# A change to a kernel

A Trainium2 kernel in raw Bass. Each change is traced through the code before it is run; then its result is given, and at the end why.

## The inputs

From the reference program:

~~~python
D_MODEL = 1024
BATCH = 1
SEQ = 256
DEPTH = 2
GRID_W = 64
CTX_LEN = 256
N_MOD = 9
SC_WIDTH = 512
SC_KSIZE = 3
ML_HEADS = 4
ML_DQK = 128
ML_DV = 256
ML_CHUNK = 64
ML_QK_W = ML_HEADS * ML_DQK
ML_V_W = ML_HEADS * ML_DV
DA_HEADS = 4
DA_HALF = 64
DA_DV = 2 * DA_HALF
DA_QK_W = DA_HEADS * 2 * DA_HALF
DA_V_W = DA_HEADS * DA_DV
Q_BLOCK = 128
ROPE_BASE = 10000.0
FFN_HIDDEN = 2816
ALPHA = (2 * DEPTH) ** 0.25
BETA = (8 * DEPTH) ** -0.25
LN_EPS = 1e-5
kernel_name = 'hybrid_conv_mlstm_diffattn_prefix_block'
_drawn_inputs = setup_inputs
def setup_inputs(seed: int = 0) -> dict:
    key = jax.random.key(seed)
    ks = iter(jax.random.split(key, 32))
    def nrm(shape, s):
        return jax.random.normal(next(ks), shape, jnp.float32) * s
    n_in = sum(mixer_split_sizes())
    f_off = 3 * SC_WIDTH + 2 * ML_QK_W + 2 * ML_V_W + 2 * ML_HEADS
    forget_bias = jnp.tile(jnp.linspace(3.0, 6.0, ML_HEADS, dtype=jnp.float32), 2)
    return {
        'x': nrm((BATCH, SEQ, D_MODEL), 1.0),
        'c': nrm((BATCH, D_MODEL), 1.0),
        'ctx': nrm((BATCH, CTX_LEN, D_MODEL), 1.0),
        'c_ctx': nrm((D_MODEL,), 1.0),
        'w_ada': nrm((DEPTH, D_MODEL, N_MOD * D_MODEL), 0.5 * D_MODEL ** -0.5),
        'b_ada': nrm((DEPTH, N_MOD * D_MODEL), 0.02),
        'ln_g': 1.0 + nrm((DEPTH, 3, D_MODEL), 0.02),
        'ln_b': nrm((DEPTH, 3, D_MODEL), 0.02),
        'ffn1_up': nrm((DEPTH, D_MODEL, 2 * FFN_HIDDEN), D_MODEL ** -0.5),
        'ffn1_down': nrm((DEPTH, FFN_HIDDEN, D_MODEL), BETA * FFN_HIDDEN ** -0.5),
        'ffn2_up': nrm((DEPTH, D_MODEL, 2 * FFN_HIDDEN), D_MODEL ** -0.5),
        'ffn2_down': nrm((DEPTH, FFN_HIDDEN, D_MODEL), BETA * FFN_HIDDEN ** -0.5),
        'w_in': nrm((DEPTH, D_MODEL, n_in), D_MODEL ** -0.5),
        'b_in': nrm((DEPTH, n_in), 0.02).at[:, f_off:f_off + 2 * ML_HEADS].add(forget_bias),
        'conv_w': nrm((DEPTH, SC_KSIZE, SC_WIDTH), SC_KSIZE ** -0.5),
        'w_sc': nrm((DEPTH, SC_WIDTH, D_MODEL), BETA * SC_WIDTH ** -0.5),
        'w_ml': nrm((DEPTH, ML_V_W, D_MODEL), BETA * ML_V_W ** -0.5),
        'w_da': nrm((DEPTH, DA_V_W, D_MODEL), BETA * DA_V_W ** -0.5),
        'w_o': nrm((DEPTH, D_MODEL, D_MODEL), BETA * D_MODEL ** -0.5),
        'lam_q1': nrm((DEPTH, DA_HALF), 0.1),
        'lam_k1': nrm((DEPTH, DA_HALF), 0.1),
        'lam_q2': nrm((DEPTH, DA_HALF), 0.1),
        'lam_k2': nrm((DEPTH, DA_HALF), 0.1),
        'da_norm_g': 1.0 + nrm((DEPTH, DA_DV), 0.02),
    }
def setup_inputs(seed=0):
    import zlib
    import numpy as np
    out = dict(_drawn_inputs(seed))
    spreads = {}
    factors = {'lam_q1': 3.371, 'lam_k1': 8.0, 'lam_q2': 8.0, 'lam_k2': 8.0, 'da_norm_g': 45.346}
    for name, (base, spread) in spreads.items():
        noise = np.random.default_rng([zlib.crc32(name.encode()), seed]).standard_normal(out[name].shape)
        drawn = base * np.exp(spread * noise) if base else spread * noise
        out[name] = jnp.asarray(drawn.astype(out[name].dtype))
    for name, factor in factors.items():
        out[name] = (out[name] * factor).astype(out[name].dtype)
    return out
~~~

## The kernel

This version passes the check below. Parts that the changes do not touch are left out, as marked.

~~~python
import math
import numpy as np
import concourse.bass as bass
from concourse import mybir
F32 = mybir.dt.float32
F32R = mybir.dt.float32r
ACT = mybir.ActivationFunctionType
ALU = mybir.AluOpType
AXX = mybir.AxisListType.X
P = 128
D = 1024
KD = D // P
SEG = 256
TOK = 2 * SEG
TT = TOK // P
DEPTH = 2
FH = 2816
KF = FH // P
# ... lines 19 to 23 left out
DA_HALF = 64
ALPHA = (2 * DEPTH) ** 0.25
EPS = 1e-5
# ... lines 27 to 32 stand in the diff
CH_UP, CH_DOWN, CH_PROJ, CH_WO = 2 * KF, 4 * KD, 48, KD
BLOCK = 4 * P
ADA_BLOCKS = N_MOD * D // BLOCK
SEC = {"sb": 0, "cg": 4, "sx": 8, "mq": 12, "mk": 16, "mv": 20, "mo": 28,
       "dq": 36, "dk": 40, "dv": 44, "gs": 48, "gm": 56, "gd": 64}
ADA_OF = {(0, "up0"): 4, (0, "down0"): 13, (0, "up1"): 16, (1, "up0"): 25, (1, "down0"): 34}
UP_BODIES, DOWN_BODIES = KF // 2, KD // 2
ADA_UP = UP_BODIES - 2
ADA_DOWN = {0: 3, 1: 2}
# ... lines 42 to 44 left out
NORMS = 3 * DEPTH
# ... lines 46 to 48 left out
ITEM = [[0], [1], [2, 3], [4, 5], [6, 7]]
ITEM_OF = [0, 1, 2, 2, 3, 3, 4, 4]
CTX, LAT = (0, slice(0, SEG)), (1, slice(SEG, TOK))
def is_wo(n):
    return n % 3 == 2
def seg_order(n):
    if n >= 5:
        return [LAT]
    return [LAT, CTX] if n == 4 else [CTX, LAT]
# ... lines 58 to 64 stand in the diff
def branches(n):
    return branch_index(n, KD - 1, len(seg_order(n)) - 1) + 1
def centre_index(n, k):
    return CENTRED_WO.index(k) if is_wo(n) else k
# ... lines 69 to 75 stand in the diff
    return before(n, branches)
def added_before(n):
    return before(n, lambda m: branches(m) - 1)
def segs_before(n):
    return before(n, lambda m: len(seg_order(m)))
def items_before(n, first):
    return before(n, lambda m: len(ITEM) * len(seg_order(m)), first)
# ... lines 83 to 87 left out
    return tile * P + (16 if tile >= 36 else 0)
def bias_at(layer, tile):
    if layer == 0:
# ... lines 91 to 103 stand in the diff
            ("dk", 1), ("sx", 3), ("sb", 3), ("mo", 0), ("mo", 1),
            ("mo", 2), ("mo", 3), ("dq", 2), ("dk", 2), ("dq", 3)]
    for h in range(HEADS):
# ... lines 107 to 119 left out
    order = list(order)
# ... lines 121 to 150 left out
    order = []
# ... lines 152 to 171 left out
GATE_CHUNKS = [[step for step in order if step[0] in GATE_KN] for order in GATE_ORDERS]
# ... lines 173 to 175 left out
PLANS, PROJ_R, PROJ_A, PROJ_D = zip(*(proj_plan(order) for order in ORDERS))
# ... lines 177 to 180 left out
PROJ_BANK = [n % (2 if n in BESIDE_ML else 4) for n in range(CH_PROJ)]
SCORE_ML = (6, 7, 2, 3)
NUMERATOR = ((6, 7), (2, 3))
def bases():
    out, r, a, d = {}, 0, 4, 4
    for layer in range(DEPTH):
        for name in ("up0", "down0", "proj", "gate", "wo", "up1", "down1"):
            out[layer, name] = (r, a, d)
            kind = name.rstrip("01")
            r += {"up": CH_UP, "down": CH_DOWN, "proj": PROJ_R[layer], "gate": 6 * KD, "wo": CH_WO}[kind]
            a += {"up": KF, "down": 0, "proj": PROJ_A[layer], "gate": 3 * KD, "wo": 0}[kind]
            d += {"up": KF, "down": branches(3 * layer + (1 if name == "down0" else 3)), "proj": PROJ_D[layer],
# ... lines 193 to 198 stand in the diff
    r = base + c
    if r < LATE:
        return r % RAW, 16 * (r // RAW + 1) + 16 * step // RAW * i, r - RAW + 1 + step * i
    slot = (r - LATE) % RAW_LATE
    before = LATE // RAW if slot < RAW else 0
    return (slot, 16 * (before + (r - LATE) // RAW_LATE + 1) + 16 * step // RAW_LATE * i,
# ... lines 205 to 217 left out
def build(nc, x, c, ctx, c_ctx, w_ada, b_ada, ln_g, ln_b, ffn1_up, ffn1_down, ffn2_up, ffn2_down,
# ... lines 219 to 221 left out
    def at(name, shape, dtype, offset=None):
        size = int(np.prod(shape[1:])) * 4
        if offset is None:
            offset = spot[0]
            spot[0] += (size + 31) // 32 * 32
        return nc.alloc_sbuf_tensor_at(name, shape, dtype, offset=offset)
    h = at("h", [P, KD, TOK], F32)
    u_hi = at("u_hi", [P, KD, TOK], F32R)
    u_lo = at("u_lo", [P, KD, TOK], F32R)
    raw = at("raw", [P, RAW, D], F32)
    w_hi = at("w_hi", [P, SPLIT, D], F32R)
    w_lo = at("w_lo", [P, SPLIT, D], F32R)
# ... lines 234 to 256 left out
    region = spot[0] = (spot[0] + P - 1) // P * P
# ... lines 258 to 260 left out
    KB = 1024
# ... lines 262 to 264 left out
    g_hi = at("g_hi", [P, KF, TOK], F32R, region)
    g_lo = at("g_lo", [P, KF, TOK], F32R, region + KF * TOK * 4)
# ... lines 267 to 297 left out
    wgt_t = at("wgt_t", [P, TOK], F32, region + 75 * KB)
    junk = at("junk", [P, P], F32, region + 77 * KB)
    z_sofar = [at(f"zp{i}", [P, TOK], F32, region + (56 + 2 * i) * KB) for i in range(4)]
    z_sofar += [at("zp4", [P, TOK], F32, region + 73 * KB), at("zp5", [P, TOK], F32, region + 77 * KB + KB // 2),
                scr[5], ada_acc1]
    gated = [scr[2], scr[3], scr[4], scr[0], scr[1]]
    z_hi = at("z_hi", [P, KD, TOK], F32R, region + 64 * KB)
    z_lo = at("z_lo", [P, KD, TOK], F32R, region + 80 * KB)
# ... lines 306 to 313 stand in the diff
        return 12 * layer + i + (4 if kind == "mo" else 0)
    def raw_tiles(slot, kt_n=KD):
# ... lines 316 to 326 stand in the diff
        sem(n) for n in ("const_in", "x_landed", "rows_in", "lam_landed", "gate_in", "wg_landed"))
    raw_in = [sem(f"raw_in{i}") for i in range(RAW_LATE)]
# ... lines 329 to 332 left out
    x_turned, hi_done, lo_done, chunk_used, evac_act, evac_dve = (
        sem(n) for n in ("x_turned", "hi_done", "lo_done", "chunk_used", "evac_act", "evac_dve"))
# ... lines 335 to 337 left out
    ada_mul, ada_turned, ada_totalled = (sem(n) for n in ("ada_mul", "ada_turned", "ada_totalled"))
    ln_pivot, ln_pivot_out, ln_cent, ln_sq, ln_added, ln_rest = (
        sem(n) for n in ("ln_pivot", "ln_pivot_out", "ln_cent", "ln_sq", "ln_added", "ln_rest"))
    ln_cols, ln_mean, ln_var, ln_std, ln_inverse, ln_spread, ln_xn, half_done = (
        sem(n) for n in ("ln_cols", "ln_mean", "ln_var", "ln_std", "ln_inverse", "ln_spread", "ln_xn", "half_done"))
# ... lines 343 to 360 left out
    def wait(eng, s, value):
        if isinstance(value, int) and value <= 0:
            return
        eng.wait_ge(s, value)
    def halves(t0):
        return [(0, slice(0, SEG)), (1, slice(SEG, TOK))] if t0 == 0 else [(1, slice(SEG, TOK))]
    def t0_of(layer, x_only=True):
# ... lines 368 to 373 left out
        layer, i = (n - 1) // 3, (n - 1) % 3
# ... lines 375 to 383 left out
        layer, i = (n - 1) // 3, (n - 1) % 3
# ... lines 385 to 408 left out
    def proj_done(layer, n):
        kind, i = NTH_PROJ[n]
        _, _, a, d = PLANS[layer][kind, i]
        _, a0, d0 = BASES[layer, "proj"]
# ... lines 413 to 416 left out
    def gate_free(layer, n):
# ... lines 418 to 420 left out
        _, a0, d0 = BASES[layer, "gate"]
# ... lines 422 to 426 left out
    for layer in range(DEPTH):
# ... lines 428 to 432 left out
    block = nc.Block()
    block.__enter__()
    @block.sync
    def _(sp):
# ... lines 437 to 448 left out
        def load(place, src, kt_n):
            slot, _, split_before = place
            wait(sp, lo_done, split_before)
            sp.dma_start(raw_tiles(slot, kt_n), src).then_inc(raw_in[slot], 16)
        def ada_load(stage2, block, j, layer, first_column):
            wait(sp, ada_mul, 16 * (block - 4) + 4 * j - 4)
# ... lines 455 to 458 left out
        def up(layer, f):
# ... lines 460 to 462 left out
            def body(i):
# ... lines 464 to 468 left out
                for q in range(4):
                    load(raw_place(base, q, i, 4), columns(src, q // 2 * P + q % 2 * FH, 2 * i * P), KD)
                    if has:
                        if isinstance(i, int) and q == 0:
                            sp.wait_ge(chunk_used, base + 1)
                        ada_load(ada_in_up, block - 2 + i, q, ada_layer, ada_column)
            body(0)
            if f == 0:
                wait(sp, chunk_used, BASES[layer, "up0"][0])
# ... lines 478 to 483 left out
        def down(layer, f):
            base = BASES[layer, f"down{f}"][0]
            src = downs[f][layer].rearrange("(k p) n -> p k n", p=P)
            block = ADA_OF.get((layer, f"down{f}"))
# ... lines 488 to 494 stand in the diff
                            sp.wait_ge(g_ready, KF * (2 * layer + f + 1))
                        ada_load(ada_in_down, block + i, q - 4, block // ADA_BLOCKS, BLOCK * (block % ADA_BLOCKS + i))
            for i in range(DOWN_BODIES):
                body(i)
        def mixer(layer):
            base = BASES[layer, "proj"][0]
# ... lines 501 to 507 left out
            if base == LATE:
                sp.wait_ge(lo_done, LATE)
# ... lines 510 to 524 left out
        for layer in range(DEPTH):
# ... lines 526 to 537 left out
    def _(pe):
# ... lines 539 to 542 left out
        def turn_x(tiles):
            pe.wait_ge(x_landed, 32)
            for d in tiles:
                if d >= 4:
                    pe.wait_ge(evac_act if d % 2 == 0 else evac_dve, (d - 4) // 2 + 1)
# ... lines 548 to 569 left out
        def ada_columns(block):
            pe.wait_ge(ada_mul, 16 * (block - 3))
            if isinstance(block, int) and block == 4:
                pe.wait_ge(ada_ev, 4)
            else:
                pe.wait_ge(ada_totalled, block - 4)
# ... lines 576 to 578 left out
            m.then_inc(ada_turned, 1)
        def chunk(r, slot, bank, parts, cols_of, first=True, last=True, ready=None, signal=chunk_used,
# ... lines 581 to 587 stand in the diff
                pe.matmul(ps[bank][:, cols_of], wh, a_hi, start=a, stop=False)
                pe.matmul(ps[bank][:, cols_of], wh, a_lo, start=False, stop=False)
                m = pe.matmul(ps[bank][:, cols_of], wl, a_hi, start=False, stop=b)
                if n == len(parts) - 1:
                    m.then_inc(signal, 1)
                if n == after_k:
                    then()
        def of(hi, lo, ks, cols_of):
            return [(hi[:, k, cols_of], lo[:, k, cols_of]) for k in ks]
        def pivot(n):
            pe.wait_ge(sum_done, sums_before(n) + pivot_tiles(n))
            t = slice(norm_t0(n), TOK)
            pe.matmul(ps[6][:, t], mean_w, scr[5][:, t], start=True, stop=True).then_inc(ln_pivot, 1)
        def halves_of(seg):
            return [slice(seg.start + t * P, seg.start + (t + 1) * P) for t in range(2)]
        def statistics(n, order):
            _, seg = seg_order(n)[order]
            one = mean_w[:, 0:1]
            pe.wait_ge(ln_rest, segs_before(n) + order + 1)
            for t, tok in enumerate(halves_of(seg)):
                pe.matmul(spread_of[order][:, t:t + 1], scr[5][:, tok], one, start=True, stop=True)
            pe.wait_ge(ln_added, added_before(n) + branch_index(n, KD - 1, order))
            for t, tok in enumerate(halves_of(seg)):
                m = pe.matmul(spread_of[order][:, 2 + t:3 + t], scr[2][:, tok], one, start=True, stop=True)
            m.then_inc(ln_cols, 1)
            pe.matmul(mean_of[order][:, seg], mean_w, scr[5][:, seg], start=True, stop=True).then_inc(ln_mean, 1)
        def spread(n, order):
            _, seg = seg_order(n)[order]
            pe.wait_ge(ln_inverse, segs_before(n) + order + 1)
            for t, tok in enumerate(halves_of(seg)):
                m = pe.matmul(spread_of[order][:, tok], stat[:, order, 6 + t:7 + t].to_broadcast([P, P]), ident,
                              start=True, stop=True)
            m.then_inc(ln_spread, 1)
        def interleaved(base, n):
            orders = seg_order(n)[0:1] if n == 4 else seg_order(n)
            items = [(order, seg, k) for order, (_, seg) in enumerate(orders) for k in range(KD)]
            for step in range(len(items) + LAG[3]):
                for q in range(4):
# ... lines 626 to 628 left out
                    order, seg, k = items[nth]
# ... lines 630 to 635 left out
                    wh, wl = (w[:, (base + q) % SPLIT, k * P:(k + 1) * P] for w in (w_hi, w_lo))
# ... lines 637 to 639 left out
                    if nth == len(items) - 1:
                        m.then_inc(chunk_used, 1)
# ... lines 642 to 646 left out
        def up(layer, f, n):
            base, a0, d0 = BASES[layer, f"up{f}"]
            t = slice(t0_of(layer) if f else 0, TOK)
            block = ADA_OF.get((layer, f"up{f}"))
            if n == 0:
                pe.wait_ge(evac_act, a0)
                pe.wait_ge(evac_dve, d0)
            interleaved(base, n)
            def body(i):
                for q in range(4):
                    pe.wait_ge(evac_act if q % 2 == 0 else evac_dve, (a0 if q % 2 == 0 else d0) - 1 + 2 * i + q // 2)
# ... lines 658 to 664 left out
        def down(layer, f):
            base, a0, d0 = BASES[layer, f"down{f}"]
            t = slice(t0_of(layer) if f else 0, TOK)
            n = 3 * layer + 2 * f + 1
            pe.wait_ge(evac_act, a0 - 1)
# ... lines 670 to 676 stand in the diff
                    if isinstance(i, int) and i == 0 and q < 4:
                        pe.wait_ge(g_ready, KF * (2 * layer + f) + DOWN_K[q][-1] + 1)
                    if q % 4 == 0:
                        pe.wait_ge(evac_dve, d0 - 1 + 2 * i + q // 4)
                    part(q, i, t)
                    if q == 6 and block is not None and isinstance(i, int) and i < ADA_DOWN[layer]:
                        ada_columns(block + i)
            body(0)
# ... lines 685 to 707 stand in the diff
            r, n, _, _ = PLANS[layer][step]
            base, a0, d0 = BASES[layer, "proj"]
            t = slice(t0_of(layer, step[0] in X_ONLY), TOK)
            if n >= 4:
                earlier = [m for m in range(n) if PROJ_BANK[m] == PROJ_BANK[n]]
                pe.wait_ge(*proj_done(layer, earlier[-1]))
                if n > BESIDE_ML[-1]:
                    pe.wait_ge(hsum_ready, nth_out(layer, HEADS - 1, TT - 1) + 1)
                chunk(base + r, (base + r) % SPLIT, PROJ_BANK[n], of(u_hi, u_lo, range(KD), t), t)
            elif n == 3:
                interleaved(base, 3 * layer + 1)
        def turn_v(layer, v):
            kind, i = ("mv", v) if v < 8 else ("dv", v - 8)
            pe.wait_ge(evac_act, BASES[layer, "proj"][1] + PLANS[layer][kind, i][2] + 1)
            g = 12 * layer + v
            wait(pe, v_placed, g - 1)
# ... lines 724 to 730 left out
        def rope(layer, i):
            kind = ("dq", i) if i < 4 else ("dk", i - 4)
            pe.wait_ge(evac_act, BASES[layer, "proj"][1] + PLANS[layer][kind][2] + 1)
            g = 8 * layer + ROPES.index(i)
            wait(pe, rope_done, g - 1)
            pe.matmul(ps[6 + g % 2][:, 0:SEG], rot_w, dqk[:, i, SEG:TOK], start=True, stop=True
                      ).then_inc(rot_done, 1)
        def gates(layer):
# ... lines 739 to 751 left out
        def ml_scores(layer, head, s):
            t0 = t0_of(layer)
            u = HEADS * layer + head
            if s == 0:
# ... lines 756 to 758 left out
                for n in range(2):
                    own, row = slice(64 * n, 64 * n + 64), 64 * n + head
# ... lines 761 to 763 left out
                base, a0, d0 = BASES[layer, "proj"]
# ... lines 765 to 831 left out
        def gated_chunk(layer, step):
# ... lines 833 to 836 left out
            hi, lo = {"sc": (ysc_hi, ysc_lo), "ml": (yml_hi, yml_lo), "da": (yda_hi, yda_lo)}.get(kind, (u_hi, u_lo))
# ... lines 838 to 842 left out
            chunk(base + n, (base + n) % SPLIT, n % 4, of(hi, lo, range(GATE_KN[kind]), t), t,
                  ready=(yda_ready, 4 * layer + 1) if step == ("da", 0) else None,
                  after_k=3 if step == ("gs", 0) else None, then=lambda: (turn_v(layer, 10), turn_v(layer, 11)))
        def mixer(layer):
# ... lines 847 to 865 left out
            base, a0, d0 = BASES[layer, "wo"]
            n = 3 * layer + 2
            segs = seg_order(n)
            def part(e, i, cols_of, signal=chunk_used, ready=None, after_k=None, then=None):
                chunk(base + 4 * i + e, (base + e) % SPLIT, e, of(z_hi, z_lo, range(KD), cols_of), cols_of,
                      ready=ready, signal=signal, after_k=after_k, then=then)
            for e in range(4):
                pe.wait_ge(*gate_free(layer, 6 * KD + e))
                part(e, 0, t, ready=(z_ready, KD * layer + 1) if e == 0 else None,
                     after_k=4 if e == 3 else None, then=lambda: pivot(n))
            if len(segs) == 2:
                for e in range(4):
                    pe.wait_ge(evac_dve, d0 + 1 + e)
                    part(e, 1, segs[0][1], half_done)
                for e in range(4):
                    pe.wait_ge(evac_dve, branch_done(n, 4 + e, 0))
# ... lines 882 to 887 left out
            else:
                for e in range(4):
                    pe.wait_ge(evac_dve, d0 + 1 + e)
# ... lines 891 to 893 left out
        for layer in range(DEPTH):
# ... lines 895 to 907 left out
    def _(act):
        chain = [0]
        def link(ins):
            chain[0] += 1
# ... lines 912 to 921 stand in the diff
                return
            split(r + step * i, r % SPLIT, raw_place(base, c + SPLIT, i, step), kn)
# ... lines 924 to 932 left out
        for layer in range(DEPTH):
# ... lines 934 to 937 left out
        for half in range(2):
            for d in range(4 * half, 4 * half + 4, 2):
                act.wait_ge(x_turned, d + 1)
                act.activation(h[:, d, :], ps[d % 4][:, :], ACT.Copy).then_inc(evac_act, 1)
# ... lines 942 to 946 left out
        def modulate(n, order, ks):
            s, seg = seg_order(n)[order]
            for k in ks:
                if k == 0 and order == 0:
                    act.wait_ge(cols_mod, n + 1)
                item, done = ITEM_OF[k], u_count(n, order, 0) - 1
                if n:
                    act.wait_ge(ln_xn, xn_count(n, order, k))
                if item >= 3:
                    act.wait_ge(u_ready, done + item - 1)
                elif order:
                    act.wait_ge(u_ready, done - 1 if item < 2 else done)
                act.activation(u32_of(k), h[:, k, seg], ACT.Identity, scale=mod_a[:, k, s:s + 1],
                               bias=mod_b[:, k, s:s + 1])
                m = act.activation(u_hi[:, k, seg], h[:, k, seg], ACT.Identity, scale=mod_a[:, k, s:s + 1],
                                   bias=mod_b[:, k, s:s + 1])
                if k == ITEM[item][-1]:
                    m.then_inc(u_hi_done, 1)
# ... lines 965 to 969 left out
        def squares(n, ks, order=0):
            for k in ks:
                own = branch_index(n, k, order)
                if k < pivot_tiles(n):
                    act.wait_ge(ln_cent, KD * (n - 1) + centre_index(n, k) + 1)
                else:
                    act.wait_ge(evac_dve, branch_done(n, k, order))
                if k < full_tiles(n):
                    t, dst = slice(norm_t0(n), TOK), scr[2] if k == 0 else scr[k % 2]
# ... lines 979 to 985 stand in the diff
        def pivot_out(n):
            t = slice(norm_t0(n), TOK)
            act.wait_ge(ln_pivot, n)
            act.activation(scr[3][:, t], ps[6][:, t], ACT.Copy, scale=KD / pivot_tiles(n)).then_inc(ln_pivot_out, 1)
# ... lines 990 to 996 left out
        def up(layer, f):
            base, a0, d0 = BASES[layer, f"up{f}"]
# ... lines 999 to 1001 left out
            def body(i):
                for q in range(4):
                    ahead(base, q, i, 4)
                    act.wait_ge(chunk_used, base + q + 1 + 4 * i)
                    if q % 2 == 0:
                        act.wait_ge(evac_dve, d0 - 1 + 2 * i + q // 2)
                        act.activation(scr[q // 2][:, t0:TOK], ps[q][:, t0:TOK], ACT.Silu).then_inc(evac_act, 1)
                    else:
                        act.wait_ge(evac_dve, d0 + 1 + 2 * i + q // 2)
# ... lines 1011 to 1020 left out
        def ada_totals(block):
            act.wait_ge(ada_turned, block - 3)
            wait(act, ada_ev, block)
            for s in range(2):
                for t in range(4):
                    own = ps[4 + s][:, t * P:(t + 1) * P]
                    m = act.activation(own, own, ACT.Copy, accum_out=ada_total[:, t, s:s + 1])
            m.then_inc(ada_totalled, 1)
        def down(layer, f):
            base = BASES[layer, f"down{f}"][0]
            block = ADA_OF.get((layer, f"down{f}"))
# ... lines 1032 to 1038 stand in the diff
            body(1)
# ... lines 1040 to 1067 stand in the diff
            else:
                deviation(n, 0)
                for k in range(KD):
                    act.wait_ge(ln_xn, xn_count(n, 0, k))
                    residual(n, (k,))
        def split_y(y, src, hi, k, t0):
            act.wait_ge(yf_ready, y + 1)
            act.activation(hi[:, k, t0:TOK], src[:, t0:TOK], ACT.Copy).then_inc(y_hi_done, 1)
        def proj(layer, step):
            kind, i = step
            base, a0, d0 = BASES[layer, "proj"]
# ... lines 1079 to 1087 left out
            act.wait_ge(chunk_used, base + r + 1)
            ct, cc = bias_at(layer, SEC[kind] + i)
            bias = cols[:, ct, cc:cc + 1]
            if kind == "cg":
                dst, func = cgt[:, t0:TOK], ACT.Identity
                if i:
                    act.wait_ge(evac_dve, d0 + PLANS[layer]["sx", i - 1][3] + 1)
            elif kind == "mq":
                dst, func = qt[:, i, t0:TOK], ACT.Identity
            elif kind in ("mv", "dv"):
                v = i if kind == "mv" else 8 + i
                wait(act, v_turned, 12 * layer + v - 1)
# ... lines 1100 to 1110 left out
        def gates(layer, part):
# ... lines 1112 to 1126 left out
        def ml_scores(layer, head, s):
# ... lines 1128 to 1133 left out
            for n in range(2):
# ... lines 1135 to 1138 left out
                for b, e in found:
                    cuts = [(b, e)]
                    if diag is not None and b <= diag * P < e:
                        own = slice(diag * P, (diag + 1) * P)
# ... lines 1143 to 1287 left out
        act.wait_ge(evac_dve, 4)
        for order in range(2):
            modulate(0, order, range(KD))
        for layer in range(DEPTH):
# ... lines 1292 to 1302 left out
    def _(dve):
# ... lines 1304 to 1311 left out
            return chain[0]
        def after(value):
# ... lines 1314 to 1322 stand in the diff
                return
            split(r + step * i, r % SPLIT, raw_place(base, c + SPLIT, i, step), kn)
# ... lines 1325 to 1332 left out
        def ada_copy(block, bank, n):
            wait(dve, ada_done, block)
            dve.tensor_copy(ada_row[0:n, :], ps[bank][0:n, :]).then_inc(ada_copied, 1)
# ... lines 1336 to 1343 left out
        def ada_add(block, layer):
            dve.wait_ge(ada_totalled, block - 3)
# ... lines 1346 to 1349 left out
        def place_x(tiles):
            for d in tiles:
                dve.wait_ge(x_turned, d + 1)
                dve.tensor_copy(h[:, d, :], ps[d % 4][:, :]).then_inc(evac_dve, 1)
# ... lines 1354 to 1360 left out
        for layer in range(DEPTH):
# ... lines 1362 to 1373 left out
        def halved_biases():
            dve.wait_ge(cols_ready, 4)
            for layer in range(DEPTH):
                for kind, n in (("mo", KD), ("gs", 3 * KD)):
                    ct, cc = bias_at(layer, SEC[kind])
                    own = cols[:, ct, cc:cc + n]
# ... lines 1380 to 1401 left out
        def low_half(n, order, item):
            _, seg = seg_order(n)[order]
            ks = ITEM[item]
            k = slice(ks[0], ks[-1] + 1)
            dve.wait_ge(u_hi_done, u_count(n, order, ks[0]))
            if len(ks) == 1:
                whole = u32_of(ks[0]).unsqueeze(1)
            else:
                whole = u32[(item - 1) % 2][:, :].rearrange("p (k t) -> p k t", k=2)
            dve.tensor_tensor(u_lo[:, k, seg], whole, u_hi[:, k, seg].bitcast(F32), ALU.subtract).then_inc(u_ready, 1)
# ... lines 1412 to 1418 left out
        def add_squares(n, ks, order=0):
            for k in ks:
                own = branch_index(n, k, order)
                dve.wait_ge(ln_sq, squares_before(n) + own + 1)
                if own > 1:
                    dve.wait_ge(ln_added, added_before(n) + own - 1)
                t = slice(norm_t0(n), TOK) if k < full_tiles(n) else seg_order(n)[order][1]
                src = scr[k % 2] if k < full_tiles(n) else scr[1]
                dve.tensor_tensor(scr[2][:, t], scr[2][:, t], src[:, t], ALU.add).then_inc(ln_added, 1)
# ... lines 1428 to 1436 left out
        def late_branch(n, k, bank, order):
            dve.wait_ge(ln_cent, KD * (n - 1) + centre_index(n, k) + 1)
            segs = seg_order(n)
            for s, seg in (segs if k < full_tiles(n) else segs[order:order + 1]):
                m = dve.scalar_tensor_tensor(h[:, k, seg], ps[bank][:, seg], gate[:, k, s:s + 1], h[:, k, seg],
                                             ALU.mult, ALU.add)
            m.then_inc(evac_dve, 1)
# ... lines 1444 to 1458 left out
        def scaled(n, order, item):
            _, seg = seg_order(n)[order]
            ks = ITEM[item]
            k = slice(ks[0], ks[-1] + 1)
            dve.wait_ge(ln_spread, segs_before(n) + order + 1)
            dve.tensor_tensor(h[:, k, seg], h[:, k, seg], over(spread_of[order][:, seg], len(ks)), ALU.mult
                              ).then_inc(ln_xn, 1)
# ... lines 1466 to 1497 left out
        def gate_weights(layer):
            dve.memset(wg_hi[:, :, :].bitcast(F32), 0.0)
            link(dve.memset(wg_lo[:, :, :].bitcast(F32), 0.0))
            dve.wait_ge(wg_landed, 16 * (layer + 1))
            hi, lo = (w[:, :, :].rearrange("p k (q n) -> p k q n", q=4)[:, :, :, 0:4] for w in (wg_hi, wg_lo))
            whole = wg_in[:, :, :].rearrange("p k (q n) -> p k q n", q=4)
            link(dve.tensor_copy(hi, whole))
            dve.tensor_tensor(lo, whole, hi.bitcast(F32), ALU.subtract).then_inc(wg_ready, 1)
        def up(layer, f):
            base, a0, d0 = BASES[layer, f"up{f}"]
# ... lines 1508 to 1538 left out
        def ada_products(stage2, block, j):
            n = 16 * (block - 4) + 4 * j
            dve.wait_ge(ada_in[j % 2], 32 * (block - 4) + 16 * (j // 2) + 16)
            if j == 0:
                wait(dve, ada_turned, block - 4)
# ... lines 1544 to 1552 left out
        def down(layer, f):
            base, _, d0 = BASES[layer, f"down{f}"]
# ... lines 1555 to 1559 left out
            def body(i):
                ada = block is not None and i < ADA_DOWN[layer]
                for q in range(8):
                    if q % 4 == 3:
# ... lines 1564 to 1593 stand in the diff
                add_squares(n, (7,), 0)
# ... lines 1595 to 1628 stand in the diff
                after(taken[0])
                scaled(n, 0, 0)
                scaled(n, 0, 1)
                after(taken[1])
                for item in range(2, len(ITEM)):
                    scaled(n, 0, item)
        def split_y(y, src, hi, lo, k, t0):
            dve.wait_ge(y_hi_done, y + 1)
            dve.tensor_tensor(lo[:, k, t0:TOK], src[:, t0:TOK], hi[:, k, t0:TOK].bitcast(F32),
                              ALU.subtract).then_inc(y_ready, 1)
        def proj(layer, step):
            kind, i = step
            base, a0, d0 = BASES[layer, "proj"]
            r, n, a, d = PLANS[layer][step]
            t0 = t0_of(layer, kind in X_ONLY)
            bank = ps[PROJ_BANK[n]]
# ... lines 1645 to 1648 left out
            if kind == "mk":
                dve.wait_ge(chunk_used, base + r + 1)
                dve.tensor_scalar(kt[:, i, :], bank[:, :], bias, DQK ** -0.5, ALU.add, ALU.mult).then_inc(evac_dve, 1)
            elif kind == "sx":
                dve.wait_ge(chunk_used, base + r + 1)
# ... lines 1654 to 1659 left out
                m.then_inc(evac_dve, 1)
                dve.wait_ge(evac_dve, d0 + d + 1)
# ... lines 1662 to 1703 left out
        def gates(layer, part):
# ... lines 1705 to 1991 left out
        for order in range(2):
# ... lines 1993 to 1996 left out
        for layer in range(DEPTH):
# ... lines 1998 to 2024 left out
def kernel(**inputs):
# ... lines 2026 to 2029 left out
    for name in _INS + ["consts"]:
        a = constants() if name == "consts" else np.ascontiguousarray(inputs[name])
        arrays[f"in_{name}"] = a
        args.append(nc.dram_tensor(f"in_{name}", a.shape, mybir.dt.from_np(a.dtype), kind="ExternalInput").ap())
    args.append(nc.dram_tensor("out_0", (1, SEG, D), F32, kind="ExternalOutput").ap())
# ... lines 2035 to 2037 left out
~~~

## The check

Each version is built for the chip and then run in the instruction-level simulator with its race detector on. The run must end, and the outputs must be finite and agree with the reference within bounds. A version can fail by a data race, a semaphore race, a deadlock, NaN or inf, wrong values, a read of memory that it has not written, or a refusal by the build. The simulator fills memory that was never written with NaN and refuses most reads of bytes that still belong to an earlier tile. The race detector takes semaphore waits and drains, with what follows from them, as order. Queue order serves between TensorE's matmuls and transposes, except in the row-tile case below; on another engine it does not order a compute instruction's write after an earlier compute instruction's read, whatever the distance. It also counts as data races, when nothing orders them, two engines on one PSUM bank and 32-partition quadrant, reads included; two matmuls from different row tiles of one tiling mode into one bank and quadrant; and two Pool instructions in which different Q7 cores both read or both write the same 16 partitions, the cores being counted from each operand's start partition. A wait on an engine's compute instruction covers its earlier compute instructions. Most reads of SBUF or PSUM bytes last written under another tensor's name are refused, padding included.

## Change 1, to the kernel above

~~~diff
--- before.py
+++ after.py
@@ -27,6 +27,7 @@
 N_MOD = 9
 MODT = N_MOD * KD
 DOWN_K = [range(0, 6), range(6, 12), range(12, 17), range(17, 22)]
+LAST_K = [range(0, 6), range(6, 12), range(12, 18), range(18, 22)]
 RAW = 2
 RAW_LATE = 4
 SPLIT = 4
@@ -58,7 +59,7 @@
 def pivot_tiles(n):
     return 3 if is_wo(n) else 6
 def full_tiles(n):
-    return 4 if is_wo(n) else 7
+    return 4 if is_wo(n) else 6
 def branch_index(n, k, order):
     full = full_tiles(n)
     return k if k < full else full + order * (KD - full) + k - full
@@ -69,7 +70,7 @@
 def before(n, count, first=1):
     return sum(count(m) for m in range(first, n))
 def halves_done(n):
-    return before(n + 1, lambda m: 4 * (len(seg_order(m)) - 1))
+    return before(n + 1, lambda m: (4 if is_wo(m) else 8) * (len(seg_order(m)) - 1))
 def sums_before(n):
     return before(n, pivot_tiles)
 def squares_before(n):
@@ -91,13 +92,13 @@
         return 2, tile
     return (2, 72 + tile) if tile < 36 else (3, tile - 36)
 def proj_order(layer):
-    order = [("mq", i) for i in range(4)] + [("gates", 0)]
+    order = [("mq", i) for i in range(4)]
     for n in range(12):
         order.append(("mk", n) if n < 4 else ("mv", n - 4))
         if n >= 5:
             order.append(("turn_v", n - 5))
-        if n in (1, 3, 5):
-            order.append(("gates", (n + 1) // 2))
+        if n in (0, 2, 4, 6):
+            order.append(("gates", n // 2))
     order += [("cg", 0), ("turn_v", 7), ("sx", 0), ("ml_gates", 0), ("sb", 0)]
     fill = [("cg", 1), ("sx", 1), ("sb", 1), ("cg", 2), ("dq", 0),
             ("dk", 0), ("sx", 2), ("sb", 2), ("cg", 3), ("dq", 1),
@@ -193,6 +194,9 @@
                   "gate": 3 * KD, "wo": branches(3 * layer + 2)}[kind]
     return out, r
 BASES, CHUNKS = bases()
+def last_chunks(n):
+    return BASES[(n - 1) // 3, "down0" if n % 3 == 1 else "down1"][0] + 4 * KD - 4
+APART = {last_chunks(n) + q: (n, q) for n in range(1, NORMS) if not is_wo(n) for q in range(4)}
 LATE = BASES[DEPTH - 1, "gate"][0]
 assert LATE % RAW == 0
 def raw_place(base, c, i=0, step=0):
@@ -306,8 +310,10 @@
     qt = at("qt", [P, HEADS, TOK], F32, region + 80 * KB)
     kt = at("kt", [P, HEADS, TOK], F32, region + 88 * KB)
     dqk = at("dqk", [P, 8, TOK], F32, region + 80 * KB)
-    wg_hi = at("wg_hi", [P, KD, P], F32R, region + 88 * KB)
-    wg_lo = at("wg_lo", [P, KD, P], F32R, region + 92 * KB)
+    wg_hi = at("wg_hi", [P, KD, P], F32R, region + 56 * KB)
+    wg_lo = at("wg_lo", [P, KD, P], F32R, region + 60 * KB)
+    apart_hi = at("apart_hi", [P, 6, P], F32R, region + 88 * KB)
+    apart_lo = at("apart_lo", [P, 6, P], F32R, region + 92 * KB)
     def value_bank(v):
         return (6 if v < 8 else 4) + v % 2
     def y_number(layer, kind, i):
@@ -316,11 +322,42 @@
         if slot < RAW:
             return raw[:, slot, :].rearrange("p (k n) -> p k n", n=P)[:, 0:kt_n, :]
         return h[:, 0:kt_n, (slot - RAW) * P:(slot - RAW + 1) * P]
-    def split_tiles(w, slot):
-        return w[:, slot, :].rearrange("p (k n) -> p k n", n=P)
+    def is_apart(r):
+        return isinstance(r, int) and r in APART
+    def apart_rows(r):
+        n, q = APART[r]
+        return slice(3 * q - 3, 3 * q - 3 + len(LAST_K[q]) // 2), seg_order(n)[1][1]
+    def split_views(r, slot, raw_slot, kn):
+        raw_view = raw_tiles(raw_slot, kn)
+        if not is_apart(r):
+            hi, lo = (w[:, slot, :].rearrange("p (k n) -> p k n", n=P)[:, 0:kn, :] for w in (w_hi, w_lo))
+        elif APART[r][1] == 0:
+            hi, lo = apart_hi[:, :, :], apart_lo[:, :, :]
+        else:
+            own, seg = apart_rows(r)
+            hi, lo = u_hi[:, own, seg], u_lo[:, own, seg]
+            raw_view = raw[:, raw_slot, 0:kn * P].rearrange("p (k n) -> p k n", n=2 * P)
+        return hi, lo, raw_view
+    def weight_tiles(r, slot, k):
+        own = slice(k * P, (k + 1) * P)
+        if not is_apart(r):
+            return w_hi[:, slot, own], w_lo[:, slot, own]
+        if APART[r][1] == 0:
+            return apart_hi[:, k, :], apart_lo[:, k, :]
+        rows_of, seg = apart_rows(r)
+        own = slice(seg.start + k % 2 * P, seg.start + (k % 2 + 1) * P)
+        return u_hi[:, rows_of.start + k // 2, own], u_lo[:, rows_of.start + k // 2, own]
+    def down_kn(c, apart=False):
+        return len((LAST_K if apart else DOWN_K)[c % 4])
+    def split_room(r):
+        if is_apart(r):
+            return last_chunks(APART[r][0]) + 4 - 4 * KD
+        if is_apart(r - SPLIT):
+            return r - 2 * SPLIT + 1
+        return r - SPLIT + 1
     ps = [nc.alloc_psum_tensor(f"ps{i}", [P, 512], F32) for i in range(8)]
     mean_of, spread_of = (ps[6], ps[4]), (ps[7], ps[5])
-    LAST_DOWN = 5
+    LAST_DOWN = (4, 5)
     def sem(name):
         return nc.alloc_semaphore(name)
     const_in, x_landed, rows_in, lam_landed, gate_in, wg_landed = (
@@ -488,7 +525,7 @@
             def body(i):
                 ada = block is not None and isinstance(i, int) and i < ADA_DOWN[layer]
                 for q in range(8):
-                    ks = DOWN_K[q % 4]
+                    ks = (LAST_K if is_apart(base + 8 * i + q) else DOWN_K)[q % 4]
                     load(raw_place(base, q, i, 8), columns(src[:, ks[0]:ks[-1] + 1, :], q // 4 * P, 2 * i * P), len(ks))
                     if ada and q >= 4:
                         if q == 4:
@@ -581,7 +618,7 @@
                   after_k=None, then=None):
             pe.wait_ge(lo_done, r + 1)
             for n, (a_hi, a_lo) in enumerate(parts):
-                wh, wl = w_hi[:, slot, n * P:(n + 1) * P], w_lo[:, slot, n * P:(n + 1) * P]
+                wh, wl = weight_tiles(r, slot, n)
                 a, b = first and n == 0, last and n == len(parts) - 1
                 if ready is not None:
                     pe.wait_ge(ready[0], ready[1] + n)
@@ -670,7 +707,9 @@
             pe.wait_ge(evac_dve, d0 - 1)
             block = ADA_OF.get((layer, f"down{f}"))
             def part(q, i, cols_of, signal=chunk_used, bank=None, after_k=None, then=None):
-                chunk(base + q + 8 * i, (base + q) % SPLIT, q // 4 if bank is None else bank, of(g_hi, g_lo, DOWN_K[q % 4], cols_of), cols_of,
+                r = base + q + 8 * i
+                ks = (LAST_K if is_apart(r) else DOWN_K)[q % 4]
+                chunk(r, (base + q) % SPLIT, q // 4 if bank is None else bank, of(g_hi, g_lo, ks, cols_of), cols_of,
                       first=(q % 4 == 0), last=(q % 4 == 3), signal=signal, after_k=after_k, then=then)
             def body(i):
                 for q in range(8):
@@ -685,23 +724,29 @@
             body(1)
             body(2)
             i = DOWN_BODIES - 1
+            segs = seg_order(n)
             pe.wait_ge(evac_dve, d0 - 1 + 2 * i)
-            for q in range(4):
-                part(q, i, t)
-                if q == 0:
-                    pivot(n)
-            pe.wait_ge(evac_dve, d0 - 1 + 2 * i + 1)
-            segs = seg_order(n)
             if len(segs) == 2:
+                for q in range(8):
+                    if q == 4:
+                        pe.wait_ge(evac_dve, d0 - 1 + 2 * i + 1)
+                    part(q, i, segs[0][1], half_done)
+                    if q == 0:
+                        pivot(n)
+                if block is not None:
+                    pe.wait_ge(ada_totalled, block + ADA_DOWN[layer] - 4)
+                part(0, i, segs[1][1], bank=LAST_DOWN[0], after_k=4, then=lambda: statistics(n, 0))
+                part(1, i, segs[1][1], bank=LAST_DOWN[0], after_k=3, then=lambda: spread(n, 0))
+                for q in range(2, 8):
+                    part(q, i, segs[1][1], bank=LAST_DOWN[q // 4])
+            else:
+                for q in range(4):
+                    part(q, i, t)
+                    if q == 0:
+                        pivot(n)
+                pe.wait_ge(evac_dve, d0 - 1 + 2 * i + 1)
                 for q in range(4, 8):
-                    part(q, i, segs[0][1], half_done)
-                part(4, i, segs[1][1], bank=LAST_DOWN, after_k=4, then=lambda: statistics(n, 0))
-                part(5, i, segs[1][1], bank=LAST_DOWN, after_k=3, then=lambda: spread(n, 0))
-                for q in range(6, 8):
-                    part(q, i, segs[1][1], bank=LAST_DOWN)
-            else:
-                for q in range(4, 8):
-                    part(q, i, segs[0][1], bank=LAST_DOWN)
+                    part(q, i, segs[0][1], bank=LAST_DOWN[1])
                 statistics(n, 0)
                 spread(n, 0)
         def proj(layer, step):
@@ -912,10 +957,11 @@
             ins.then_inc(act_chain, 1)
             act.wait_ge(act_chain, chain[0])
         def split(r, slot, place, kn=KD):
-            wait(act, chunk_used, r - SPLIT + 1)
+            wait(act, chunk_used, split_room(r))
             raw_slot, landed, _ = place
             act.wait_ge(raw_in[raw_slot], landed)
-            act.activation(split_tiles(w_hi, slot)[:, 0:kn, :], raw_tiles(raw_slot, kn), ACT.Copy).then_inc(hi_done, 1)
+            hi, _, whole = split_views(r, slot, raw_slot, kn)
+            act.activation(hi, whole, ACT.Copy).then_inc(hi_done, 1)
         def ahead(base, c, i=0, step=0, kn=KD):
             r = base + c + SPLIT
             if isinstance(i, int) and r + step * i >= CHUNKS:
@@ -979,7 +1025,7 @@
                     earlier = k - 2
                 else:
                     t, dst = seg_order(n)[order][1], scr[1]
-                    earlier = own - 1 if k > full_tiles(n) else full_tiles(n) - 1
+                    earlier = own - 1
                 if k and earlier > 0:
                     act.wait_ge(ln_added, added_before(n) + earlier)
                 act.activation(dst[:, t], h[:, k, t], ACT.Square).then_inc(ln_sq, 1)
@@ -1032,7 +1078,7 @@
             n = 3 * layer + 2 * f + 1
             def body(i):
                 for q in range(8):
-                    ahead(base, q, i, 8)
+                    ahead(base, q, i, 8, down_kn(q))
                     if q == 6 and block is not None and isinstance(i, int) and i < ADA_DOWN[layer]:
                         ada_totals(block + i)
             body(0)
@@ -1040,28 +1086,31 @@
             body(2)
             i = DOWN_BODIES - 1
             sqrt_table()
-            ahead(base, 0, i, 8)
+            two = len(seg_order(n)) == 2
+            ahead(base, 0, i, 8, down_kn(0, two))
             pivot_out(n)
             squares(n, (0, 1))
-            ahead(base, 1, i, 8)
+            ahead(base, 1, i, 8, down_kn(1, two))
             squares(n, (2, 3))
-            ahead(base, 2, i, 8)
+            ahead(base, 2, i, 8, down_kn(2, two))
             squares(n, (4, 5))
-            ahead(base, 3, i, 8)
-            squares(n, (6,))
-            squares(n, (7,), 0)
-            if len(seg_order(n)) == 2:
+            ahead(base, 3, i, 8, down_kn(3, two))
+            squares(n, (6, 7))
+            if two:
                 deviation(n, 0)
                 ahead(base, 4, i, 8)
                 modulate(n, 0, (0,))
                 ahead(base, 5, i, 8)
-                modulate(n, 0, (1, 2, 3))
+                modulate(n, 0, (1,))
+                ahead(base, 6, i, 8)
+                squares(n, (6,), 1)
+                modulate(n, 0, (2, 3))
+                ahead(base, 7, i, 8)
+                modulate(n, 0, (4, 5))
                 squares(n, (7,), 1)
-                ahead(base, 6, i, 8)
-                modulate(n, 0, (4, 5))
+                modulate(n, 0, (6,))
                 deviation(n, 1)
-                ahead(base, 7, i, 8)
-                modulate(n, 0, (6, 7))
+                modulate(n, 0, (7,))
                 modulate(n, 1, range(KD))
                 if f:
                     silu_table()
@@ -1314,9 +1363,9 @@
             dve.wait_ge(dve_chain, value)
         def split(r, slot, place, kn=KD):
             dve.wait_ge(hi_done, r + 1)
-            wait(dve, chunk_used, r - SPLIT + 1)
-            dve.tensor_tensor(split_tiles(w_lo, slot)[:, 0:kn, :], raw_tiles(place[0], kn),
-                              split_tiles(w_hi, slot)[:, 0:kn, :].bitcast(F32), ALU.subtract).then_inc(lo_done, 1)
+            wait(dve, chunk_used, split_room(r))
+            hi, lo, whole = split_views(r, slot, place[0], kn)
+            dve.tensor_tensor(lo, whole, hi.bitcast(F32), ALU.subtract).then_inc(lo_done, 1)
         def ahead(base, c, i=0, step=0, kn=KD):
             r = base + c + SPLIT
             if isinstance(i, int) and r + step * i >= CHUNKS:
@@ -1564,30 +1613,29 @@
                         e = q // 4
                         dve.wait_ge(chunk_used, base + q + 1 + 8 * i)
                         add_branch(2 * i + e, e, t0, d0 + e + 1 + 2 * i, s0 + e + 2 * i)
-                    ahead(base, q, i, 8)
+                    ahead(base, q, i, 8, down_kn(q))
                     if ada and q in ADA_STEP:
                         ada_products(ada_in_down, block + i, ADA_STEP[q])
                 if ada:
                     ada_add(block + i, block // ADA_BLOCKS)
             body(0)
-            if f == 0:
-                gate_weights(layer)
             body(1)
             body(2)
             i = DOWN_BODIES - 1
-            ahead(base, 0, i, 8)
+            two = len(seg_order(n)) == 2
+            ahead(base, 0, i, 8, down_kn(0, two))
             centre(n, (0, 1, 2, 3))
-            ahead(base, 1, i, 8)
+            ahead(base, 1, i, 8, down_kn(1, two))
             centre(n, (4, 5, 6, 7))
             add_squares(n, (1, 2))
-            ahead(base, 2, i, 8)
+            ahead(base, 2, i, 8, down_kn(2, two))
             add_squares(n, (3, 4))
-            ahead(base, 3, i, 8)
+            ahead(base, 3, i, 8, down_kn(3, two))
             add_squares(n, (5,))
-            dve.wait_ge(chunk_used, base + 8 * i + 4)
-            late_branch(n, 6, 0, 0)
-            add_squares(n, (6,))
-            if len(seg_order(n)) == 2:
+            if two:
+                dve.wait_ge(half_done, halves_done(n) - 4)
+                late_branch(n, 6, 0, 0)
+                add_squares(n, (6,), 0)
                 dve.wait_ge(half_done, halves_done(n))
                 late_branch(n, 7, 1, 0)
                 add_rest(n, 7, 0)
@@ -1595,34 +1643,42 @@
                 variance(n, 0)
                 inverse(n, 0)
                 taken = take_mean(n, 0, 0, 4)
-                ahead(base, 4, i, 8)
                 after(taken)
                 scaled(n, 0, 0)
                 scaled(n, 0, 1)
+                ahead(base, 4, i, 8)
+                low_half(n, 0, 0)
                 taken = take_mean(n, 0, 4, KD)
-                low_half(n, 0, 0)
                 ahead(base, 5, i, 8)
+                low_half(n, 0, 1)
+                dve.wait_ge(chunk_used, base + 8 * i + 4)
+                late_branch(n, 6, LAST_DOWN[0], 1)
                 scaled(n, 0, 2)
-                low_half(n, 0, 1)
+                ahead(base, 6, i, 8)
+                add_squares(n, (6,), 1)
                 after(taken)
                 scaled(n, 0, 3)
                 low_half(n, 0, 2)
+                scaled(n, 0, 4)
+                ahead(base, 7, i, 8)
+                low_half(n, 0, 3)
                 dve.wait_ge(chunk_used, base + 8 * i + 8)
-                late_branch(n, 7, LAST_DOWN, 1)
+                late_branch(n, 7, LAST_DOWN[1], 1)
                 add_rest(n, 7, 1)
-                scaled(n, 0, 4)
                 add_squares(n, (7,), 1)
-                ahead(base, 6, i, 8)
-                low_half(n, 0, 3)
+                low_half(n, 0, 4)
                 variance(n, 1)
                 inverse(n, 1)
-                ahead(base, 7, i, 8)
-                low_half(n, 0, 4)
                 taken = take_mean(n, 1, 0, 4), take_mean(n, 1, 4, KD)
                 all_items(n, 1, taken)
+                if f == 0:
+                    gate_weights(layer)
             else:
+                dve.wait_ge(chunk_used, base + 8 * i + 4)
+                late_branch(n, 6, 0, 0)
+                add_squares(n, (6,))
                 dve.wait_ge(chunk_used, base + 8 * i + 8)
-                late_branch(n, 7, LAST_DOWN, 0)
+                late_branch(n, 7, LAST_DOWN[1], 0)
                 add_rest(n, 7, 0)
                 add_squares(n, (7,), 0)
                 taken = without_mean(n, 0)
~~~

### Trace

**Step 1. Inventory, in diff order.**
- `LAST_K` added: reduction rows 6, 6, 6, 4.
- `full_tiles` for down norms goes 7 to 6. This feeds `branch_index`, `branches`, and the indices of `evac_dve`, `ln_sq` and `ln_added`.
- `halves_done`: 8 per two-segment down norm.
- `proj_order`: gates parts now follow mk0, mk2, mv0 and mv2.
- `last_chunks`, `APART`: chunk numbers whose weights live elsewhere.
- `wg_hi/lo` move to region+56/60 KB. `apart_hi/lo` go at 88/92 KB.
- `split_views`, `weight_tiles`, `split_room`, `down_kn` are new. `LAST_DOWN` becomes banks (4, 5).
- SP load row sets change. PE `chunk` takes `weight_tiles`, and the last down body runs segment 0 of both tiles before segment 1.
- ACT: `split`, the `squares` wait, and the order of the last body.
- DVE: `split`, the last body order, `gate_weights` moved to the end.

**Step 2. Which chunks are apart?** For n=1, `last_chunks` is base+28. n=3 uses layer 0 down1 and n=4 layer 1 down0; n=6 is outside `range(1, NORMS)`. So chunks base+28..31 are q=4..7 of body i=3. ACT and DVE `ahead(base, 0..3, 3, 8, ...)` give r=base+28..31 with kn 6, 6, 6, 4. SP loads the same counts through `is_apart(base + 8 * i + q)`. The three agree.

**Step 3. Apart addresses.** q=1 takes u rows 0..2, q=2 rows 3..5, q=3 rows 6..7: eight rows exactly. The raw view is [P,3,256] or [P,2,256], equal to `u_hi[:, own, seg]`. Tile k is read from row k//2, half k%2, matching the split. For q=0, `apart_hi` is 3 KB in 88..91 and `apart_lo` 92..95; g_lo ends at 88 KB.

**Step 4. May u be overwritten that early?** `split_room` for an apart chunk is last_chunks+4-32 = base. `chunk_used >= base` means the up phase, the last reader of u, has finished on TensorE. Segment 1 is used, while `modulate(n, 0)` writes segment 0. Rewriting segment 1 needs `ln_xn` of order 1, after DVE's `wait_ge(chunk_used, base + 8 * i + 8)`. No overlap.

**Step 5. Ordinary slots after apart ones.** For r=base+32, `is_apart(r - SPLIT)` gives room r-7=base+25. Slot 0 was last read by chunk base+24, whose segment 1 part raises `chunk_used` to base+25. r=base+35 needs base+28. These are reachable before the segment 1 parts of chunks 28..31.

**Step 6. PSUM.** Segment 0 uses banks 0 and 1, segment 1 banks 4 and 5. DVE reads bank 0 after four half_done increments, while TensorE writes bank 1; bank 4 after chunk_used base+28, while bank 5 is written. Order 0 statistics use banks 6 and 7. The Trainium skill's PSUM page makes bank and quadrant the unit, and these differ. ACT's ada work touches banks 4 and 5; the last block raises `ada_totalled` to block+ADA_DOWN-4, exactly the new wait.

**Step 7. Counts.** With full=6, indices are k=0..5, then 6 and 7 of order 0 at 6 and 7, then 6 and 7 of order 1 at 8 and 9. DVE emits late branches in that order, and ACT squares follow it. `squares` waiting own-1 protects scr[1]: 5, 6, 7, 8. `half_done` rises eight times, waits at total-4 and total. For a wo norm the stricter `earlier` at order 1 depends on lines left out.

**Step 8. wg at 56..64 KB.** This lies in g_lo (44..88 KB). `gate_weights` now runs after DVE has waited for base+32, so g reads are over. It fully memsets both names before partial copies. Gate matmuls may now follow mk0, since kt no longer shares bytes. Other users of 56..64 KB in the projection are partly left out; z_sofar is printed and belongs to later gating.

**Step 9. Can the last body run, first norm n=1?** ACT: aheads 0..3 interleaved with squares 0..5, then squares 6, 7. DVE: aheads 0..3, adds to 5, late 6, late 7. TensorE has all weights by then. DVE's `variance(n, 0)`, `inverse(n, 0)` meet ACT's `deviation(n, 0)`, which ACT reaches directly after squares 7. DVE scales items 0 and 1; both meet at ahead 4. Low 0, ahead 5, low 1, late 6 order 1, item 2, ahead 6 and add 6 order 1 each find ACT ahead or level. Item 3, low 2, item 4, ahead 7 and low 3 also close: ACT's `modulate(n, 0, (4, 5))` needs two earlier low halves, already issued.

**Step 10. The tail of that body.** ACT now runs `modulate(n, 0, (4, 5))`, `squares(n, (7,), 1)`, `modulate(n, 0, (6,))`, `deviation(n, 1)`, `modulate(n, 0, (7,))`. DVE runs `late_branch(n, 7, LAST_DOWN[1], 1)`, `add_rest`, `add_squares(n, (7,), 1)`, `low_half(n, 0, 4)`, `variance(n, 1)`, `inverse(n, 1)`.

What does `low_half(n, 0, 4)` need? It waits `u_hi_done >= u_count(n, order, 6)`. `modulate` increments only `if k == ITEM[item][-1]`, and ITEM[4] is [6, 7]. So tile 6 alone gives no increment; the fifth comes from tile 7, which ACT issues after `deviation(n, 1)`.

What does `deviation(n, 1)` need? Its body is left out. The printed names show the chain: `ln_var` then `ln_std` then `ln_inverse`, with DVE owning `variance` and `inverse`, and ACT calling `sqrt_table()` before this body. A square root of the variance must await DVE's `variance(n, 1)`. DVE cannot reach it: it sits in `low_half(n, 0, 4)`.

**Step 11. Does anything break the cycle?** The old DVE order had `variance`, `inverse`, ahead 7, then `low_half(n, 0, 4)`, matching ACT's `deviation`, ahead 7, `modulate(6, 7)`. The new order puts the low half first while ACT still places tile 7 behind the deviation. ACT and DVE queues are strict FIFO, so neither later instruction can pass. No other printed increment of `u_hi_done` is available for that item.

**Step 12. Weighing.** The address, room and bank changes hold. The ring is ACT `deviation(1)` → DVE `variance(1)` → DVE `low_half(0,4)` → ACT `modulate(7)` → ACT `deviation(1)`. It is met on every schedule in the first down phase of layer 0, before mixer or output code. The remaining doubt is the unseen deviation body. The forecast is a deadlock.

Verdict before the run: it deadlocks (chance of passing: 5 in 100).

### Result

The version deadlocked.

~~~text
DeadlockException: Deadlock detected!
simulate(): machine quiescent with 46 timeline(s) still parked — deadlock:
  core 0 I-13274: parked on SemWait { wait: SyncWait { sync_type: semaphore, id: 145, ant_name: Some("ln_var"), wait_mode: sem_ge_imm, wait_value: Some(2), wait_reg: None }, receive_overhead_ns: 8 }
  core 0 I-16934: parked on SemWait { wait: SyncWait { sync_type: semaphore, id: 152, ant_name: Some("u_hi_done"), wait_mode: sem_ge_imm, wait_value: Some(15), wait_reg: None }, receive_overhead_ns: 7 }
  core 0 I-21495: parked on SemWait { wait: SyncWait { sync_type: semaphore, id: 96, ant_name: Some("barrier_Pool_Activation_PE_DVE_SP_gather"), wait_mode: sem_ge_imm, wait_value: Some(4), wait_reg: None }, receive_overhead_ns: 8 }
  core 0 I-2906: parked on SemWait { wait: SyncWait { sync_type: semaphore, id: 147, ant_name: Some("ln_inverse"), wait_mode: sem_ge_imm, wait_value: Some(2), wait_reg: None }, receive_overhead_ns: 29 }
[cut]
~~~

## Trying a fix

Steps 10 to 12 found it: `ln_var` 2 is ACT's `deviation(1, 1)`, `u_hi_done` 15 is DVE's `low_half(1, 0, 4)`, and `ln_inverse` 2 is TensorE's `spread(1, 1)`. The repair must publish variance first; moving the low half behind `inverse(n, 1)` keeps the new ACT order.

~~~diff
--- before.py
+++ after.py
@@ -1667,7 +1667,7 @@
                 add_rest(n, 7, 1)
                 add_squares(n, (7,), 1)
-                low_half(n, 0, 4)
                 variance(n, 1)
                 inverse(n, 1)
+                low_half(n, 0, 4)
                 taken = take_mean(n, 1, 0, 4), take_mean(n, 1, 4, KD)
                 all_items(n, 1, taken)
~~~

DVE now gives `ln_var` 2 before it asks for `u_hi_done` 15, so ACT can pass the deviation and issue tile 7. TensorE already stands at `ln_inverse` 2, so its order 1 statistics do not await the last low half. No count or address changes. The remaining risk is a fault hidden behind the stop: the moved gate weights, the new gates order or a later norm, partly in left-out lines. A pass is more likely than not. Chance of passing: 77 in 100.

The patched version passed the check.

The pass confirms the cycle and its cure: variance and inverse again precede the last low half, and the wait graph closes. It gives up only the early place of `low_half(n, 0, 4)`; the rest of the change stays. By the printed lines, moving ACT's `deviation(n, 1)` behind tile 7 would be another place to mend, untested; so the repair did not have to publish the variance first, as the text before the run said. The readings of `ln_var` and `ln_inverse` rest partly on left-out bodies. The patched version was not run on a chip.

## Why change 1 failed

The deciding rule comes from the code and the message: in-order engines must not form a ring in which each waits on something that the next one issues only behind its own wait. Before the change, DVE ran `variance(n, 1)` and `inverse(n, 1)` ahead of `low_half(n, 0, 4)`, in step with ACT's order.

A chip would hang as well: the Trainium skill's page on hangs names an unsatisfiable set of semaphore waits as a cause.

The trace in hindsight. The forecast was right, and by the real cause. Steps 10 and 11 decided it, and both hold. Step 10 rested on the unseen body of `deviation`; the parked `ln_var` wait supports its inference. Step 7 left the wo norms' `earlier` open and step 8 left other users of 56 to 64 KB open. The patched version keeps those lines and passes, which settles both for this check.

To carry over. When work of two engines is reordered around a mutual handoff, write both issue orders side by side and match each wait with the instruction that signals it. Where a two-tile item signals only on its last tile, the wait must be placed against that last tile.
